# A change to a kernel

A Trainium2 kernel in Tile. Each change is traced through the code before it is run; then its result is given, and at the end why.

## The inputs

From the reference program:

~~~python
D_MODEL = 1024
BATCH = 1
SEQ = 256
DEPTH = 2
HEAD_DIM = 64
ROPE_THETA = 10000.0
A_Q_HEADS = 8
A_KV_HEADS = 2
A_WINDOW = 128
A_BLOCK = 128
B_Q_HEADS = 8
B_Q_RANK = 256
B_IDX_HEADS = 8
B_IDX_DIM = HEAD_DIM
B_TOPK_MAX = 256
B_QBLOCK = 128
C_HEADS = 16
C_BLOCK = 256
C_TOPK = 3
C_QCHUNK = 16
D_FF = 4 * D_MODEL
N_EVEN = (DEPTH + 1) // 2
N_ODD = DEPTH // 2
DN_ALPHA = (2 * DEPTH) ** 0.25
DN_BETA = (8 * DEPTH) ** -0.25
LN_EPS = 1e-5
RMS_EPS = 1e-6
AB_WIDTHS = (A_Q_HEADS * HEAD_DIM, A_KV_HEADS * HEAD_DIM, A_KV_HEADS * HEAD_DIM,
             B_Q_RANK, HEAD_DIM, HEAD_DIM, B_IDX_DIM, B_IDX_HEADS)
AB_IN_WIDTH = sum(AB_WIDTHS)
AB_MIX_WIDTH = (A_Q_HEADS + B_Q_HEADS) * HEAD_DIM
C_WIDTH = C_HEADS * HEAD_DIM
kernel_name = "hybrid_swa_dsa_moba_deepnorm_adaln"
_drawn_inputs = setup_inputs
def setup_inputs(seed: int = 0) -> dict:
    key = jax.random.key(seed)
    ks = jax.random.split(key, 20)
    f32 = jnp.float32
    n = lambda k, shp, s: jax.random.normal(k, shp, f32) * s
    D = D_MODEL
    return {
        "x": n(ks[0], (BATCH, SEQ, D), 1.0),
        "c": n(ks[1], (BATCH, D), 1.0),
        "positions": jnp.broadcast_to(jnp.arange(SEQ, dtype=jnp.int32)[None, :], (BATCH, SEQ)),
        "ab_w_in": n(ks[2], (N_EVEN, D, AB_IN_WIDTH), D ** -0.5),
        "ab_q_norm": 1.0 + n(ks[3], (N_EVEN, B_Q_RANK), 0.02),
        "ab_w_uq": n(ks[4], (N_EVEN, B_Q_RANK, B_Q_HEADS * HEAD_DIM), B_Q_RANK ** -0.5),
        "ab_w_uiq": n(ks[5], (N_EVEN, B_Q_RANK, B_IDX_HEADS * B_IDX_DIM), B_Q_RANK ** -0.5),
        "ab_sinks": n(ks[6], (N_EVEN, A_Q_HEADS), 1.0),
        "ab_w_out": n(ks[7], (N_EVEN, AB_MIX_WIDTH, D), AB_MIX_WIDTH ** -0.5 * DN_BETA),
        "c_w_in": n(ks[8], (N_ODD, D, 3 * C_WIDTH), D ** -0.5),
        "c_w_out": n(ks[9], (N_ODD, C_WIDTH, D), C_WIDTH ** -0.5 * DN_BETA),
        "ada_w": n(ks[10], (DEPTH, 2, D, 3 * D), 0.1 * D ** -0.5),
        "ada_b": n(ks[11], (DEPTH, 2, 3 * D), 0.02),
        "ln_g": 1.0 + n(ks[12], (DEPTH, 2, D), 0.02),
        "ln_b": n(ks[13], (DEPTH, 2, D), 0.02),
        "mlp_w1": n(ks[14], (DEPTH, D, D_FF), D ** -0.5),
        "mlp_w2": n(ks[15], (DEPTH, D_FF, D), D_FF ** -0.5 * DN_BETA),
    }
def setup_inputs(seed=0):
    import zlib
    import numpy as np
    out = dict(_drawn_inputs(seed))
    spreads = {}
    factors = {'ab_q_norm': 8.0, 'ab_sinks': 8.0}
    for name, (base, spread) in spreads.items():
        noise = np.random.default_rng([zlib.crc32(name.encode()), seed]).standard_normal(out[name].shape)
        drawn = base * np.exp(spread * noise) if base else spread * noise
        out[name] = __import__('jax').numpy.asarray(drawn.astype(out[name].dtype))
    for name, factor in factors.items():
        out[name] = (out[name] * factor).astype(out[name].dtype)
    return out
~~~

## The kernel

This version passes the check below. Parts that the changes do not touch are left out, as marked.

~~~python
import math
from contextlib import ExitStack, contextmanager
import numpy as np
import concourse.bass as bass
import concourse.mybir as mybir
import concourse.tile as tile
from concourse._compat import with_exitstack
from concourse.masks import make_identity
F32 = mybir.dt.float32
BF16 = mybir.dt.bfloat16
F32R = mybir.dt.float32r
I32 = mybir.dt.int32
AF = mybir.ActivationFunctionType
ALU = mybir.AluOpType
P = 128
D = 1024
KT = 8
NB = 2
HD = 64
ALPHA = 4 ** 0.25
LN_EPS = 1e-5
RMS_EPS = 1e-6
NEG = -1e38
SENT = -2e38
BIG = 3e38
NTOP = 64
IW_SCALE = 8 ** -0.5 * 64 ** -0.5
S_ADAB, S_LNG, S_LNB, S_QN, S_SINK, S_INV, S_C, S_END = 0, 96, 128, 160, 162, 170, 202, 210
NRAW = 4
NSPLIT = 6
SPLITS_LATER, ADA_LATER, ROWS_LATER = 200, 300, 0
LATER = {("ci", 0, 0): -1000, ("ci", 0, 1): -1000, ("w2", 0, 15, 0): -300, ("w2", 0, 15, 1): -300, ("co", 1, 1): -300, ("wo", 2, 0): 400, ("ada", 1, 6): 600, ("ada", 1, 7): 600, "cM1": 30, "cO011": -300, "cO100": 100, "wO000": 60, "wO100": 120, "wO101": 60, "wO110": -40, "wY10": -80}
BEHIND = {("w1", 0, 1, 0): "moments0", ("w1", 0, 1, 1): "norm0", ("w2", 0, 0, 0): "norm0",
          **{("ci", j, part): "norm" for j in (2, 3) for part in range(2)}}
X_STEPS = ({8: 4, 9: 4}, 13), ({i: 1 for i in range(3, 11)}, 12)
DIRECT = {("ada", 0, 8): "wh", ("ada", 0, 9): "wh", ("ada", 0, 10): "wl", ("ada", 0, 11): "wl", ("ada", 1, 0): "wh", ("ada", 1, 1): "wl"}
BESIDE = {"a0": [2, 2, 2, 2], "a1": [2, 2, 2, 2], "b0": [2, 2, 0, 0], "b1": [1, 1, 1, 1], "c10": [3, 1, 1, 1]}
def cw_parts(value, bits, count):
    parts, rest = [], value
    for _ in range(count):
        e = math.floor(math.log2(abs(rest)))
        q = 2.0 ** (e - bits + 1)
        c = math.floor(rest / q) * q
        parts.append(c)
        rest -= c
    return parts
@with_exitstack
def trunk(ctx: ExitStack, tc, c, x, pos, small, ln, ada, w_g, w_g1, w_uq, w_out, c_in, c_out, w1, w2, out):
    nc = tc.nc
    const = ctx.enter_context(tc.tile_pool(name="const", bufs=1))
    wp = ctx.enter_context(tc.tile_pool(name="wp", bufs=NRAW))
    sp = ctx.enter_context(tc.tile_pool(name="sp", bufs=NSPLIT))
    hp = ctx.enter_context(tc.tile_pool(name="hp", bufs=1))
    work = ctx.enter_context(tc.tile_pool(name="work", bufs=1))
    psum = ctx.enter_context(tc.tile_pool(name="psum", bufs=1, space=bass.MemoryType.PSUM))
    def pa(name):
        return psum.tile([P, 512], F32, name=name, tag="a", bufs=2)
    def pb(name):
        return psum.tile([P, 512], F32, name=name, tag="b", bufs=2)
    def pc(name):
        return psum.tile([P, 512], F32, name=name, tag="c", bufs=2)
    def pd(name):
        return psum.tile([P, 512], F32, name=name, tag="d", bufs=2)
    def col(shape, name, bufs=4, dtype=F32):
        return work.tile(shape, dtype, name=name, tag=name, bufs=bufs)
    def by_tensor(key):
        return key[0] == "ada" and (key[1] == 0 and key[2] >= 8 or key[1] == 1 and key[2] < 6)
    @contextmanager
    def later(n):
        if not n:
            yield
            return
        at = tc.cur_priority
        tc.cur_priority = at + n
        yield
        tc.cur_priority = at + (tc.cur_priority - at - n)
    def ada_ss(i):
        return [("ada", i, k) for k in range(8)]
    def ada_g(i):
        return [("ada", i, 8 + j) for j in range(4)]
    plan = [tuple(int(n) if n.isdigit() else n for n in key.split("_")) for key in (
        "g_0 g1_0 ada_0_2 ada_0_3 g_1 g1_1 ada_0_4 ada_0_5 g_2 g1_2 ada_0_6 ada_0_7 g_3 g1_3 "
        "uq ada_0_8 ada_0_9 ada_0_10 ada_0_11 ada_1_0 ada_1_1 wo_0 ada_1_2 wo_1 ada_1_3 ada_1_4 "
        "ada_1_5 wo_2 wo_3 ada_1_6 ada_1_7"
    ).split()]
    def mlp_plan(l, more, room):
        more, p = list(more), [("w1", l, 0)]
        for i in range(16):
            p += [("w1", l, j) for j in {13: (14, 15), 14: ()}.get(i, (i + 1,)) if j < 16] + [("w2", l, i)]
            take = room[i]
            p += more[:take]
            more = more[take:]
        assert not more
        return p
    plan += mlp_plan(0, ada_g(1) + ada_ss(2) + ada_g(2) + ada_ss(3)[:6], [0, 0] + 6 * [2] + 2 * [1] + 4 * [2] + [0, 0])
    plan += [("ci", j) for j in range(8)] + ada_ss(3)[6:7] + [("ci", 8), ("ci", 9)] + ada_ss(3)[7:] + [("ci", 10), ("ci", 11)]
    plan += [("co", j) for j in range(4)]
    plan += mlp_plan(1, ada_g(3), [0, 0] + 4 * [1] + 10 * [0])
    place = {key: i for i, key in enumerate(plan)}
    source = {"ada": lambda i, o: ada[i, o], "g": lambda k: w_g[k], "g1": lambda k: w_g1[k], "uq": lambda: w_uq,
              "wo": lambda j: w_out[j], "ci": lambda j: c_in[j], "co": lambda j: c_out[j],
              "w1": lambda l, i: w1[l, i], "w2": lambda l, i: w2[l, i]}
    firsts = []
    raw, parts, state = {}, {}, {"next": 0, "taken": 0, "half": 0, "critical": None, "rows": None, "copied": None, "columns": None}
    def direct():
        return sum(key[0] in ("g", "g1") or key in DIRECT for key in plan[state["taken"]:state["next"] + 1])
    def fill():
        while state["next"] < len(plan) and state["next"] < state["taken"] + NRAW + direct():
            key = plan[state["next"]]
            src = source[key[0]](*key[1:])
            if key[0] in ("g", "g1"):
                cuts, tag = ((0, 712, 1424), "wl") if key[0] == "g" else ((0, 1024), "wh")
                parts[key] = []
                for lo, hi in zip(cuts, cuts[1:]):
                    t = sp.tile([P, 1024], F32, name="w_" + key[0], tag=tag)[:, :hi - lo]
                    nc.sync.dma_start(t, src[:, lo:hi])
                    parts[key].append(t)
                state["next"] += 1
                if key == ("g1", 0):
                    load_early(1)
                continue
            if key in DIRECT:
                parts[key] = [sp.tile([P, 1024], F32, name="w_ada", tag=DIRECT[key]) for _ in range(2)]
                for j, t in enumerate(parts[key]):
                    nc.sync.dma_start(t, src[:, j * D:(j + 1) * D])
                state["next"] += 1
                continue
            t = wp.tile([P, 2048], F32, name="w_" + "_".join(map(str, key)), tag="w")
            if key[:2] == ("ada", 0) and key[2] < 8:
                for j in range(2):
                    nc.sync.dma_start(t[:, j * D:(j + 1) * D], src[:, j * D:(j + 1) * D])
            else:
                nc.sync.dma_start(t[:, :src.shape[1]], src)
            raw[key] = t
            state["next"] += 1
    def split(dh, dl, src, eng=nc.vector):
        state["cast"] = nc.scalar.copy(dh, src)
        return eng.tensor_sub(dl, src, dh.bitcast(F32))
    def take():
        key = plan[state["taken"]]
        w = raw.get(key)
        if key in DIRECT:
            ada_rows(key, parts[key])
        elif w is None:
            pass
        elif key[0] == "uq":
            parts[key] = [w[:, :1024], w[:, 1024:]]
        elif by_tensor(key):
            with later(ROWS_LATER):
                ada_rows(key, [w[:, :D], w[:, D:]])
        elif key[0] == "ada":
            j = state["half"]
            with later(LATER.get(key, ADA_LATER)):
                state["half"] = ada_product(key, j, w[:, j * D:(j + 1) * D])
            if state["half"]:
                return
        else:
            cuts = (0, 1024, 2048)
            parts[key] = []
            for part, (lo, hi) in enumerate(zip(cuts, cuts[1:])):
                if key in (("w1", 0, 0), ("w1", 1, 0), ("w2", 0, 15)):
                    wh, wl = (work.tile([P, 1024], F32R, name=n, tag="q4", bufs=5) for n in ("wh", "wl"))
                elif key in (("wo", 0), ("co", 0)):
                    if lo == 0:
                        wide = [t.rearrange("p k q -> p (k q)") for t in new_hT()]
                    wh, wl = wide[0][:, lo:hi], wide[1][:, lo:hi]
                elif key == ("ci", 0):
                    if lo == 0:
                        wh, wl = (work.tile([P, 1040], F32R, name=n, tag="vv", bufs=2)[:, :1024] for n in ("wh", "wl"))
                    else:
                        wh = sp.tile([P, 1024], F32R, name="wh", tag="wh")
                        wl = work.tile([P, 6, 256], F32R, name="wl", tag="keys").rearrange("p a k -> p (a k)")[:, :1024]
                else:
                    wh = sp.tile([P, 1024], F32R, name="wh", tag="wh")[:, :hi - lo]
                    wl = sp.tile([P, 1024], F32R, name="wl", tag="wl")[:, :hi - lo]
                half = (*key, part)
                with later(LATER.get(half, SPLITS_LATER)):
                    state["split"] = split(wh, wl, w[:, lo:hi], nc.gpsimd if key[0] == "wo" else nc.vector)
                    behind(BEHIND.get(half), state["split"])
                if key[0] == "wo":
                    behind("exp", state["cast"])
                if half == ("w2", 0, 15, 1):
                    state["early"] = state["cast"]
                if key in (("ci", 0), ("ci", 1)):
                    firsts.append((state["cast"], state["split"]))
                parts[key].append((wh, wl))
        state["taken"] += 1
        fill()
    def beside(count=1):
        while count > 0 and state["taken"] < len(plan):
            key = plan[state["taken"]]
            if key[0] != "ada" and key not in [("wo", j) for j in range(4)]:
                break
            count -= (key[0] == "ada") * (1 + by_tensor(key))
            take()
    def need(key):
        while place[key] >= state["taken"]:
            take()
        if by_tensor(key):
            ada_columns()
            ada_end()
        return parts.get(key)
    def ahead(count):
        while count and state["taken"] < len(plan):
            if plan[state["taken"]][0] != "ada":
                count -= 1
            take()
    def mm3(ps, a, b, start, stop):
        return [nc.tensor.matmul(ps, a[0], b[0], start=start, stop=False),
                nc.tensor.matmul(ps, a[0], b[1], start=False, stop=False),
                nc.tensor.matmul(ps, a[1], b[0], start=False, stop=stop)]
    crow = work.tile([1, 1040], F32, name="crow", tag="vv", bufs=2)[:, :D]
    nc.sync.dma_start(crow, c)
    sm = const.tile([P, S_END], F32, name="sm")
    nc.sync.dma_start(sm, small)
    posi = const.tile([P, NB], I32, name="posi")
    nc.sync.dma_start(posi, pos)
    early = {}
    def load_early(k):
        for j in range(2):
            early[k, j] = work.tile([P, D], F32, name="early", tag="q4", bufs=5)
            nc.sync.dma_start(early[k, j], ada[0, k, :, j * D:(j + 1) * D])
    xt = []
    for b in range(NB):
        t = const.tile([P, D], F32, name=f"x{b}")
# ... lines 226 to 229 left out
    ones = work.tile([1, 1040], F32, name="ones", tag="vv", bufs=2)[:, :P]
    nc.gpsimd.memset(ones, 1.0)
    cB = const.tile([P, D], F32, name="cB")
# ... lines 233 to 236 left out
    cT = const.tile([P, KT], F32, name="cT")
    nc.scalar.activation(cT, sm[:, S_C:S_C + KT], AF.Silu)
    ident = const.tile([P, P], F32, name="ident")
    make_identity(nc, ident)
    four = const.tile([P, 1], F32, name="four")
    nc.vector.tensor_reduce(out=four, in_=ident[:, ::32], op=ALU.add, axis=mybir.AxisListType.X)
    identb = const.tile([P, P], BF16, name="identb")
    nc.gpsimd.tensor_copy(identb, ident)
    mA = const.tile([P, 256], F32, name="mA")
    mC = const.tile([P, 256], F32, name="mC")
# ... lines 247 to 254 left out
    sel = const.tile([24, KT, P], BF16, name="sel")
# ... lines 256 to 259 left out
    mhalf = const.tile([P, 1], F32, name="mhalf")
    nc.gpsimd.memset(mhalf, -0.5)
    def rsqrt(dst, src):
        state["pow"] = nc.gpsimd.tensor_tensor(out=dst, in0=src, in1=mhalf, op=ALU.pow)
    nsink = const.tile([P, 8], F32, name="nsink")
    nc.gpsimd.tensor_scalar(nsink, sm[:, S_SINK:S_SINK + 8], -1.0, None, op0=ALU.mult)
    mods = [const.tile([P, 24], F32, name=f"mod{i}") for i in range(4)]
    facA = [const.tile([P, KT], F32, name=f"facA{i}") for i in range(4)]
    facB = [const.tile([P, KT], F32, name=f"facB{i}") for i in range(4)]
    def ada_bias(key, j):
        _, i, o = key
        ch = o + 8 * j if o < 8 else 2 * o + j
        return mods[i][:, ch:ch + 1], sm[:, S_ADAB + 24 * i + ch:S_ADAB + 24 * i + ch + 1]
    def ada_product(key, j, w):
        junk = work.tile([P, D], BF16, name="junk", tag="junk", bufs=1)
        m, bias = ada_bias(key, j)
        state[key, j] = nc.vector.tensor_tensor_reduce(out=junk, in0=w, in1=cB, scale=1.0, scalar=bias,
                                                       op0=ALU.mult, op1=ALU.add, accum_out=m)
        if key[0] == "ada" and key[1:] in ((1, 6), (1, 7)):
            lates.append(state[key, j])
        if j == 1:
            ada_factors(key)
        return 1 - j
    lates = []
    def behind(what, m):
        if what in state:
            tc.add_manual_dep(m.ins, state[what].ins.name, mybir.DependencyInfo(
                mybir.DependencyClass.NoSync, mybir.DependencyReason.DATA))
    def in_turn(m):
        behind("turn", m)
        state["turn"] = m
    def ada_rows(key, w):
        ada_columns()
        ps = pa("ps_ada")
        for k in range(KT):
            g = slice(32 * (k % 4), 32 * (k % 4 + 1))
            in_turn(nc.tensor.matmul(ps[g, :256], cT[:, k:k + 1].to_broadcast([P, 32]),
                                     w[k // 4][:, 256 * (k % 4):256 * (k % 4 + 1)], start=k < 4, stop=k >= 4))
        state["rows"] = key, ps
    def ada_copy():
        ada_end()
        if state["rows"] is None:
            return
        (key, ps), state["rows"] = state["rows"], None
        rows = work.tile([P, 512], F32, name="adarows", tag="r2", bufs=8)[:, :256]
        behind("exp", nc.scalar.copy(rows, ps[:, :256]))
        state["copied"] = key, ps, rows
    def ada_columns():
        ada_end()
        ada_copy()
        if state["copied"] is None:
            return
        (key, ps, rows), state["copied"] = state["copied"], None
        for j in range(2):
            in_turn(nc.tensor.matmul(ps[:, 256 + j:257 + j], rows[:, j * P:(j + 1) * P], four, start=True, stop=True))
        state["columns"] = key, ps
    def ada_end():
        if state["columns"] is None:
            return
        (key, ps), state["columns"] = state["columns"], None
        _, i, o = key
        a, z, step = (o, o + 9, 8) if o < 8 else (2 * o, 2 * o + 2, 1)
        behind("least", nc.vector.tensor_add(mods[i][:, a:z:step], ps[:, 256:258],
                                             sm[:, S_ADAB + 24 * i + a:S_ADAB + 24 * i + z:step]))
        ada_factors(key)
# ... lines 325 to 341 left out
    def row_bcast(cols, name):
# ... lines 343 to 351 left out
        rows = work.tile([24, P], BF16, name="bcrows", tag="bcrows", bufs=2)
        nc.scalar.copy(rows, ps[:24, :P])
        r = const.tile([P, D], F32, name=name, tag=name, bufs=1)
# ... lines 355 to 360 left out
    def gate_row(i):
        need(("ada", i, 11))
        gc = col([P, KT], "gcol", 2)
        nc.vector.tensor_scalar_add(gc, mods[i][:, 16:24], 1.0)
        return row_bcast(gc, "gateB")
    def ln_rows(i):
        t = [const.tile([P, D], F32, name=n, tag=n, bufs=1) for n in ("lngB", "lnbB")]
        for j in range(2):
            nc.sync.dma_start(t[j], ln[j, i:i + 1].to_broadcast([P, D]))
        return t
    def new_hT():
        return [hp.tile([P, KT, 256], F32R, name=n, tag=n) for n in ("hTh", "hTl")]
    def modulate(src, b, i, hT):
        for h in range(2):
# ... lines 375 to 378 left out
            t = work.tile([P, 4, P], F32, name="h32", tag="r2", bufs=8)
# ... lines 380 to 389 left out
    def project(ps, hT, b, pieces, n=512):
        per = KT // 4
        for k in range(KT):
            wh, wl = need(pieces[k // 4])[k // per % 2]
            s = slice((k % per) * n, (k % per + 1) * n)
            q = slice(b * P, (b + 1) * P)
            mm3(ps[:, :n], (hT[0][:, k, q], hT[1][:, k, q]), (wh[:, s], wl[:, s]), k == 0, k == KT - 1)
    def rope(src, heads, b, dsts, eng=nc.vector):
        t1 = work.tile([P, 8, HD], F32, name="rope1", tag="r2", bufs=8)[:, :heads]
        t2 = work.tile([P, 8, HD], F32, name="rope2", tag="r2", bufs=8)[:, :heads]
        cs = cosT[:, b:b + 1, :].to_broadcast([P, heads, HD])
        lo = sinT[:, b:b + 1, :32].to_broadcast([P, heads, 32])
        hi = sinT[:, b:b + 1, 32:].to_broadcast([P, heads, 32])
        eng.tensor_mul(t1, src, cs)
        eng.tensor_mul(t2[:, :, :32], src[:, :, 32:], lo)
        eng.tensor_mul(t2[:, :, 32:], src[:, :, :32], hi)
        for d, view in dsts:
            state["vector"] = eng.tensor_add(d, view(t1), view(t2))
    plain = lambda t: t
    def evac(ps, n=512):
        t = work.tile([P, 512], F32, name="evac", tag="r2", bufs=8)
        nc.scalar.copy(t[:, :n], ps[:, :n])
        return t
    def heads_of(t):
        return t.rearrange("p (h d) -> p h d", d=HD)
    def to_T(srcs, dst):
        ps = pc("ps_T")
        for j, s in enumerate(srcs):
            nc.tensor.transpose(ps[:, j * P:(j + 1) * P], s, ident)
        for d, rows in dst:
            nc.scalar.copy(d[rows], ps[rows, :len(srcs) * P].rearrange("p (n q) -> p n q", q=P))
    def attend(b, qT, kT, vv, mask, y, apart, sinks, side=""):
# ... lines 422 to 426 left out
        for p0 in (0, 2):
            pv = pd("ps_pv")
            for half in range(2):
                ada_copy()
                pipe.append(half_step(b, p0, half, qT, kT, vv, mask, y, heads, head, sinks, negm, pv))
                advance()
                count = next(room)
                beside(count) if count else ada_columns()
                yield
    pipe = []
    def advance():
        for s in pipe[::-1]:
            if next(s, pipe) is pipe:
                pipe.remove(s)
    def drain():
        while pipe:
            advance()
    def half_step(b, p0, half, qT, kT, vv, mask, y, heads, head, sinks, negm, pv):
        nk = P * (b + 1)
        ps = pb("ps_s")
        pr = work.tile([P, 2, 256], F32, name="prob", tag="prob", bufs=3)
# ... lines 448 to 463 left out
        flat = work.tile([P, 512], F32, name="probT", tag="probT", bufs=2)[:, :2 * nk]
# ... lines 465 to 486 left out
        nc.vector.tensor_mul(yv, pv[:, :, :, :64], den.to_broadcast([P, 2, 2, HD]))
    def together(*gens):
        gens = list(gens)
        while gens:
            for g in list(gens):
                if next(g, gens) is gens:
                    gens.remove(g)
    def y_half(y, yT, h):
        ps = pc("ps_yT")
        for j in range(4):
            nc.tensor.transpose(ps[:, j * P:(j + 1) * P], y[:, (4 * h + j) * P:(4 * h + j + 1) * P], ident)
        t = evac(ps)
        split(yT[0][:, 4 * h:4 * h + 4], yT[1][:, 4 * h:4 * h + 4], t.rearrange("p (n q) -> p n q", q=P))
    def new_yT(b):
        hi = work.tile([P, KT, P], F32R, name="yTh", tag="q4", bufs=5)
        if b == 0:
            return hi, work.tile([P, KT, P], F32R, name="yTl", tag="q4", bufs=5)
        lo = work.tile([P, 1040], F32R, name="yTl", tag="vv", bufs=2)[:, :D]
        return hi, lo.rearrange("p (n q) -> p n q", n=KT)
    def out_part(ps, yT, key, kq, start, stop):
        halves = need(key)
        for k in range(4):
            wh, wl = halves[k // 2]
            s = slice((k % 2) * 512, (k % 2 + 1) * 512)
            kt = 4 * kq + k
            mm3(ps, (yT[0][:, kt], yT[1][:, kt]), (wh[:, s], wl[:, s]), start and k == 0, stop and k == 3)
    def new_z():
        return work.tile([P, D], F32, name="z", tag="w4", bufs=2), col([P, 2, 6], "stats")
    def residual(b, h, ps, gB, zst):
        z, st = zst
        s = slice(h * 512, (h + 1) * 512)
        m = nc.vector.tensor_mul(z[:, s], ps, gB[:, s])
        nc.vector.scalar_tensor_tensor(z[:, s], in0=xt[b][:, s], scalar=ALPHA, in1=z[:, s], op0=ALU.mult, op1=ALU.add)
        return m, nc.vector.bn_stats(st[:, h], z[:, s])
    def moments(st):
        mv = col([P, 2], "mv")
        nc.vector.bn_aggr(mv, st.rearrange("p a s -> p (a s)"))
        rs = col([P, 1], "rs")
        state["moments"] = nc.vector.tensor_scalar_add(rs, mv[:, 1:2], LN_EPS)
        rsqrt(rs, rs)
        return mv, rs
    def norm(b, zst):
        z, st = zst
        mv, rs = moments(st)
        state["moments%d" % b] = state["moments"]
        for h in range(2):
            s = slice(h * 512, (h + 1) * 512)
            m = nc.vector.tensor_scalar(z[:, s], z[:, s], mv[:, 0:1], rs, op0=ALU.subtract, op1=ALU.mult)
            state["norm"] = state["norm%d" % b] = m
    def new_x(zs, gb):
        for b in range(NB):
            for h in range(2):
                s = slice(h * 512, (h + 1) * 512)
                behind("vector", nc.vector.tensor_mul(xt[b][:, s], zs[b][0][:, s], gb[0][:, s]))
                yield
                behind("vector", nc.vector.tensor_add(xt[b][:, s], xt[b][:, s], gb[1][:, s]))
                yield
    def renew(finish, gb, i):
        need(("ada", i, 7))
        zs = [new_z() for b in range(NB)]
        hT = new_hT()
# ... lines 548 to 561 left out
    xT = [work.tile([P, 4, 256], F32, name=f"xT{h}", tag="w4", bufs=2) for h in range(2)]
# ... lines 563 to 567 left out
    def group(ps, b, k, hk, s):
        w = need(("g", k // 2))[k % 2]
        nc.tensor.matmul(ps[b][:, :s.stop - s.start], hk[:, b * P:(b + 1) * P], w[:, s], start=k == 0, stop=k == KT - 1)
    for k in range(KT):
        if k < 2:
            for j in range(2):
                ada_product(("ada", 0, k), j, early[k, j])
        else:
            need(("ada", 0, k))
        if k == 0:
            h32 = hp.tile([P, KT, 256], F32, name="h32", tag="hTh")
# ... lines 579 to 590 left out
    posf = const.tile([P, NB], F32, name="posf")
    m = nc.vector.tensor_copy(posf, posi)
    tc.add_manual_dep(m.ins, state[("ada", 0, 1), 1].ins.name, mybir.DependencyInfo(
        mybir.DependencyClass.NoSync, mybir.DependencyReason.DATA))
    ang = const.tile([P, NB, 32], F32, name="ang")
    for b in range(NB):
        nc.vector.tensor_scalar_mul(ang[:, b], sm[:, S_INV:S_INV + 32], posf[:, b:b + 1])
    kk = const.tile([P, NB, 32], F32, name="kk")
# ... lines 599 to 605 left out
    cosT = const.tile([P, NB, HD], F32, name="cosT")
    sinT = const.tile([P, NB, HD], F32, name="sinT")
# ... lines 608 to 614 left out
    warm = const.tile([P, 1], F32, name="warm")
    nc.scalar.activation(warm, cosT[:, 0, :1], AF.Exp)
    acc, g0 = g0, work.tile([P, 1040], F32, name="g0", tag="vv", bufs=2)
# ... lines 618 to 622 left out
    pair = work.tile([P, 4, 256], F32, name="pair", tag="pair")
    mB, cqT = pair[:, :2], pair[:, 2:]
    keys = work.tile([P, 6, 256], F32, name="keys", tag="keys")
# ... lines 626 to 629 left out
    iw = work.tile([P, NB, 8], F32, name="iw")
    vB = work.tile([P, NB, 65], F32, name="vB")
    vA = work.tile([P, NB, 2, 65], F32, name="vA")
    nc.gpsimd.memset(vB[:, :, 64:], 1.0)
    nc.gpsimd.memset(vA[:, :, :, 64:], 1.0)
    for b in range(NB):
        t = g0[b]
        sq = work.tile([P, D], BF16, name="junk", tag="junk", bufs=1)
        ss = col([P, 1], "ss")
        nc.vector.tensor_tensor_reduce(out=sq[:, :256], in0=t[:, :256], in1=t[:, :256], scale=1.0, scalar=0.0,
                                       op0=ALU.mult, op1=ALU.add, accum_out=ss)
        nc.vector.tensor_scalar(ss, ss, 1.0 / 256, RMS_EPS, op0=ALU.mult, op1=ALU.add)
        rsqrt(ss, ss)
        cqn = work.tile([P, 256], F32, name="cqn", tag="prob2", bufs=2)
        nc.vector.tensor_scalar_mul(cqn, t[:, :256], ss)
        ps = pc("ps_cq")
        for j in range(2):
            nc.tensor.transpose(ps[:, j * P:(j + 1) * P], cqn[:, j * P:(j + 1) * P], ident)
        for j in range(2):
            nc.scalar.activation(cqT[:, j, b * P:(b + 1) * P], ps[:, j * P:(j + 1) * P], AF.Copy,
                                 scale=sm[:, S_QN + j:S_QN + j + 1])
    for b in range(NB):
        t = g0[b]
        q = slice(b * P, (b + 1) * P)
        kd = work.tile([P, 4, 2, HD], F32, name="kd", tag="r2", bufs=8)[:, :2]
        rope(t[:, 256:512].rearrange("p (a t d) -> p a t d", a=2, t=2)[:, :, 0, :], 2, b,
             [(kd[:, :, 0], plain), (kd[:, :, 1], plain)])
        ps = pc("ps_kd")
        for j in range(2):
            nc.tensor.transpose(ps[:, j * P:(j + 1) * P], kd[:, j].rearrange("p a d -> p (a d)"), ident)
        for half in range(2):
            rows = slice(half * HD, (half + 1) * HD)
            nc.scalar.copy(ikT[half][rows, q], ps[rows, P:2 * P])
        for half in range(2):
            rows = slice(half * HD, (half + 1) * HD)
            nc.scalar.copy(bkT[half][rows, q], ps[rows, :P])
        nc.gpsimd.tensor_copy(vB[:, b, :64], t[:, 320:384])
        nc.vector.tensor_scalar_mul(iw[:, b], t[:, 448:456], IW_SCALE)
    def q4(name):
        return work.tile([P, 4, 256], F32, name=name, tag="q4", bufs=5)
    def to_qT(qf, dst, b):
        n = P // len(dst)
        to_T([qf[:, j * P:(j + 1) * P] for j in range(4)],
             [(d[:, :, b * P:(b + 1) * P], slice(i * n, (i + 1) * n)) for i, d in enumerate(dst)])
    iqT, aqT = q4("iqT"), q4("aqT")
    bqT = work.tile([P, 1040], F32, name="bqT", tag="vv", bufs=2)[:, :1024].rearrange("p (n q) -> p n q", n=4)
    hf = lambda t: t.rearrange("p (h q) d -> p h q d", h=2)
    def b_queries(which, b):
        ps = pa("ps_uq")
        q = slice(b * P, (b + 1) * P)
        for k in range(2):
            w = need(("uq",))[k]
            nc.tensor.matmul(ps, cqT[:, k, q], w[:, which * 512:which * 512 + 512], start=k == 0, stop=k == 1)
        return ps
    def b_rope(ps, dst, b):
        qr = work.tile([P, 8, HD], F32, name="qr", tag="r2", bufs=8)
        rope(heads_of(ps), 8, b, [(qr, plain)])
        to_qT(qr.rearrange("p h d -> p (h d)"), dst, b)
    def a_rope(ps, b):
        qr = work.tile([P, 4, 2, HD], F32, name="qr", tag="r2", bufs=8)
        rope(heads_of(ps), 8, b, [(qr.rearrange("p q h d -> p h q d"), hf)])
        to_qT(qr.rearrange("p q h d -> p (q h d)"), [aqT], b)
    def a_krope(t, b):
        kr = work.tile([P, 8, HD], F32, name="kr", tag="r2", bufs=8)
        rope(heads_of(t[:, :P]), 2, b, [(kr[:, :2], plain)])
        nc.vector.tensor_copy(vA[:, b, :, :64], heads_of(t[:, P:256]))
        ps = pc("ps_T")
        nc.tensor.transpose(ps[:, :P], kr[:, :2].rearrange("p h d -> p (h d)"), ident)
        for half in range(2):
            rows = slice(half * HD, (half + 1) * HD)
            nc.scalar.copy(akT[half][rows, b * P:(b + 1) * P], ps[rows, :P])
    def index(b):
        nk = P * (b + 1)
        m = mC[:, P:] if b == 0 else mC
        sc = work.tile([P, 256], F32, name="score", tag="prob2", bufs=2)
        first = True
        for p0 in (0, 2):
            for half in range(2):
                ps = pb("ps_i")
                rl = work.tile([P, 2, 256], F32, name="rl", tag="prob", bufs=3)
                for j in range(2):
                    nc.tensor.matmul(ps[:, j * 256:j * 256 + nk], iqT[:, p0 + j, b * P:(b + 1) * P],
                                     ikT[half][:, :nk], start=True, stop=True)
                nc.scalar.activation(rl[:, :, :nk], ps.rearrange("p (j k) -> p j k", j=2)[:, :, :nk], AF.Relu)
                for j in range(2):
                    hd = 2 * (p0 + j) + half
                    nc.vector.scalar_tensor_tensor(sc[:, :nk], in0=rl[:, j, :nk], scalar=iw[:, b, hd:hd + 1],
                                                   in1=(m if first else sc[:, :nk]), op0=ALU.mult, op1=ALU.add)
                    first = False
        return sc
    def select(b, sc):
        nk = P * (b + 1)
        m = mC[:, P:] if b == 0 else mC
        for r in range(NTOP // 8):
            mx = col([P, 8], "mx")
            nc.vector.max(out=mx, in_=sc[:, :nk])
            nc.vector.match_replace(out=sc[:, :nk], in_to_replace=mx, in_values=sc[:, :nk], imm_value=SENT)
            if r % 2 and r < NTOP // 8 - 1:
                yield
        nc.vector.scalar_tensor_tensor(mB[:, b, :nk], in0=m, scalar=SENT, in1=sc[:, :nk], op0=ALU.add, op1=ALU.subtract)
    ys = [work.tile([P, D], F32, name=f"y{b}", tag="w4", bufs=2) for b in range(NB)]
    def a_prep(b):
        a_krope(ak[b], b)
        a_rope(aq[b], b)
    def a_side(b):
        yield from attend(b, aqT, lambda p, half: akT[half], lambda kb, hd: vA[:, kb, hd // 4], mA[:, P:] if b == 0 else mA,
                          ys[b][:, :512], True, True, "a%d" % b)
    def b_side(b):
        yield from attend(b, bqT, lambda p, half: bkT[half], lambda kb, hd: vB[:, kb], mB[:, b, :P * (b + 1)], ys[b][:, 512:],
                          False, False, "b%d" % b)
    scores = [None, None]
    def index_keys(b):
        scores[b] = index(b)
    def steps(*todo):
        for f, *args in todo:
            with later(LATER.get(names[f] + str(args[0]), 0)):
                f(*args)
            yield
    def iq(b):
        b_rope(b_queries(1, b), [iqT], b)
    def bq(b):
        b_rope(b_queries(0, b), [bqT], b)
    a_prep(0)
    iq(0)
    iq(1)
    with later(40):
        for b in range(NB):
            bq(b)
    picks = {}
    def pick(b):
        if b not in picks:
            picks[b] = select(b, scores[b])
        next(picks[b], None)
    todo = {"i": index_keys, "q": bq, "s": pick, "a": a_prep, "k": iq}
    names = {f: n for n, f in todo.items()}
    st = ["a0", "i0 a1 i1 s0", "a1", "s0 s0 s0 s1", "b0", "b1"]
    side = lambda n: (a_side if n[0] == "a" else b_side)(int(n[1]))
    ops = lambda t: steps(*[(todo[n[0]], int(n[1])) for n in t.split()])
    together(side(st[0]), ops(st[1]))
    together(side(st[2]), ops(st[3]))
    def mixed_out(ys, name, i, first, second, under_first, under_second, after):
        yT, accs, zs, got = [None, None], {}, {}, {}
        got["ln"] = ln_rows(i)
        def step(s):
            op, *n = s
            b = int(n[0]) if n else 0
            if op in todo:
                with later(LATER.get(s, 0)):
                    todo[op](b)
            if op == "Y":
                if n[1] == "0":
                    yT[b] = new_yT(b)
                with later(LATER.get(name[0] + s, 0)):
                    y_half(ys[b], yT[b], int(n[1]))
                if n[1] == "1":
                    zs[b] = new_z()
            elif op == "O":
                h, kq = int(n[1]), int(n[2])
                if (b, h) not in accs:
                    accs[b, h] = pa("ps_out")
                need((name, 2 * h + kq))
                with later(LATER.get(name[0] + s, 0)):
                    out_part(accs[b, h], yT[b], (name, 2 * h + kq), kq, kq == 0, kq == 1)
            elif op == "G":
                with later(LATER.get(name[0] + s, 0)):
                    got["gate"] = gate_row(i)
            elif op == "R":
                with later(LATER.get(name[0] + s, 0)):
                    residual(b, int(n[1]), accs[b, int(n[1])], got["gate"], zs[b])
            elif op == "N":
                with later(LATER.get(name[0] + s, 0)):
                    norm(b, zs[b])
            elif op == "M":
                if b == 0:
                    need(("ada", i + 1, 7))
                    got["h"] = new_hT()
                with later(LATER.get(name[0] + s, -100)):
                    modulate(zs[b][0], b, i + 1, got["h"])
        def go(todo):
            for group in todo.split("|"):
                for s in group.split():
                    step(s)
                yield
        together(first, go(under_first))
        together(second, go(under_second))
        while lates:
            behind("least", lates.pop())
        drain()
        together(go(after))
        def rest():
            step("M1")
            return new_x([zs[0], zs[1]], got["ln"])
        return got["h"], rest
    hT, rest = mixed_out(ys, "wo", 0, side(st[4]), side(st[5]),
                         "s1 Y00 | s1 | s1 O000 Y10 | O100",
                         "G | | Y01 O001 R00",
                         "O010 O011 R01 N0 Y11 | M0 O101 | O110 R10 | O111 R11 | N1")
    def mlp(l, hT, rest, rows):
        held = l == 0
        steps, at = X_STEPS[l]
        acc = [[(pd if b else pa)("ps_m2") for h in range(2)] for b in range(NB)]
        us = {}
        def first(i):
            halves = need(("w1", l, i))
            ps = pb("ps_m1")
            for f in range(2):
                for k in range(KT):
                    wh, wl = halves[k // 4]
                    s = slice((k % 4) * 256 + f * P, (k % 4) * 256 + (f + 1) * P)
                    mm3(ps[:, f * 256:(f + 1) * 256], (wh[:, s], wl[:, s]), (hT[0][:, k], hT[1][:, k]), k == 0, k == KT - 1)
            r = work.tile([P, 512], F32, name="relu", tag="r2", bufs=8)
            uh = work.tile([P, 512], F32R, name="uh", tag="r2", bufs=8)
            ul = work.tile([P, 512], F32R, name="ul", tag="r2", bufs=8)
            m = nc.scalar.activation(r, ps, AF.Relu)
            if held and i == 15:
                behind("early", m)
            nc.scalar.activation(r, r, AF.Square)
            state["vector"] = split(uh, ul, r)
            us[i] = uh, ul
        def first_tokens(i, b):
            halves = need(("w1", l, i))
            q = slice(b * P, (b + 1) * P)
            ps = pb("ps_m1")[:, :256]
            for k in range(KT):
                wh, wl = halves[k // 4]
                s = slice((k % 4) * 256, (k % 4 + 1) * 256)
                mm3(ps, (hT[0][:, k, q], hT[1][:, k, q]), (wh[:, s], wl[:, s]), k == 0, k == KT - 1)
            r = work.tile([P, 512], F32, name="relu", tag="r2", bufs=8)
            if b == 0:
                us[i] = [work.tile([P, 512], F32R, name=n, tag="r2", bufs=8) for n in ("uh", "ul")]
            nc.scalar.activation(r[:, :256], ps, AF.Relu)
            pt = pc("ps_u")
            for f in range(2):
                nc.tensor.transpose(pt[:, f * P:(f + 1) * P], r[:, f * P:(f + 1) * P], ident)
            nc.scalar.activation(r[:, 256:], pt[:, :256], AF.Square)
            split(*(u.rearrange("p (f t) -> p f t", f=2)[:, :, q] for u in us[i]),
                  r[:, 256:].rearrange("p (f t) -> p f t", f=2))
        def second(i, b, h):
            halves = need(("w2", l, i))
            for f in range(2):
                s = slice(f * 256 + b * P, f * 256 + (b + 1) * P)
                wh, wl = halves[f]
                o = slice(h * 512, (h + 1) * 512)
                for m in mm3(acc[b][h], (us[i][0][:, s], us[i][1][:, s]), (wh[:, o], wl[:, o]),
                             i == 0 and f == 0, i == 15 and f == 1):
                    if i > 13 or b and i == 13:
                        behind("last", m)
                        state["last"] = m
        need(("w1", l, 1))
        for i in range(2):
            first_tokens(i, 0)
        more = rest()
        for i in range(2):
            first_tokens(i, 1)
        for i in range(16):
            if i >= 1:
                need(("w2", l, i - 1))
            if held and i == 15:
                need(("w2", l, i))
                ahead(2)
            if i > 1:
                first(i)
            if held and i == 15:
                for cast, low in firsts:
                    behind("cast", cast)
                behind("vector", firsts[0][1])
            if i == at:
                gB, gb = rows()
            for _ in range(steps.get(i, 0)):
                next(more)
            if i < 15:
                need(("w1", l, i + 1))
            if 1 <= i < 15:
                for b in range(NB):
                    for h in range(2):
                        if not (b and i == 14):
                            second(i - 1, b, h)
        need(("w2", l, 15))
        def finish(b, zst):
            for i in range(14 - b, 15) if held or not b else ():
                for h in range(2):
                    second(i, b, h)
            for h in range(2):
                for i in range(13, 16) if b and not held else (15,):
                    second(i, b, h)
                m, done = residual(b, h, acc[b][h], gB, zst)
                behind("firsts" if held and b else None if held else "done", m)
                state["done"] = done
        return finish, gb
    finish, gb = mlp(0, hT, rest, lambda: (gate_row(1), ln_rows(1)))
    hT, more = renew(finish, gb, 2)
    ys = [work.tile([P, D], F32, name=f"y{b}", tag="w4", bufs=2) for b in range(NB)]
    def c_project(g, got):
        qT = q4("cqT_")
        kT = [q4("ckT_"), work.tile([P, 4 + 2 * g, 256], F32, name="ckT_", tag=("pair", "keys")[g])[:, :4]]
        for half in range(2):
            nc.gpsimd.memset(kT[half][(1 - half) * HD:(2 - half) * HD], 0.0)
        vv = work.tile([P, 1040], F32, name="vv", tag="vv", bufs=2)
        vv = vv.rearrange("p (b h e) -> p b h e", b=NB, h=8)
        got += [qT, kT, vv]
        nc.gpsimd.memset(vv[:, :, :, 64:], 1.0)
        def products(part, b):
            ps = (pd if g == 0 and b else pa)("ps_c")
            project(ps, hT, b, [("ci", 6 * g + 2 * part), ("ci", 6 * g + 2 * part + 1)])
            if part == 2:
                nc.scalar.copy(vv[:, b, :, :64], heads_of(ps))
            else:
                b_rope(ps, ([qT], kT)[part], b)
        for part, b in ([(0, 0), (1, 0), (0, 1), (1, 1)] if g == 0 else [(0, 0), (0, 1), (1, 0), (1, 1)]) + [(2, 0), (2, 1)]:
            products(part, b)
            if b == 1:
                ahead(1)
            if g == 0 and (part, b) != (0, 0):
                for _ in range(2):
                    next(more, None)
            yield
    def c_attend(g, got, blocks=range(NB)):
        qT, kT, vv = got
        for b in blocks:
            yield from attend(b, qT, lambda p, half: kT[half][:, p], lambda kb, hd: vv[:, kb, hd], mC[:, P:] if b == 0 else mC,
                              ys[b][:, g * 512:(g + 1) * 512], False, False, "c%d%d" % (g, b))
    got = [[], []]
    together(c_project(0, got[0]))
    together(c_attend(0, got[0]), c_project(1, got[1]))
    hT, rest = mixed_out(ys, "co", 2, c_attend(1, got[1], [0]), c_attend(1, got[1], [1]),
                         "| | Y00 | | O000 | | Y10",
                         "G | O100 | Y01 O001 R00 | O010 | O011 R01 | N0",
                         "Y11 O101 O110 R10 O111 R11 N1 M0")
    finish, gb = mlp(1, hT, rest, lambda: (gate_row(3), ln_rows(3)))
    zs = [new_z() for b in range(NB)]
    for b in range(NB):
        finish(b, zs[b])
        z = zs[b][0]
        mv, rs = moments(zs[b][1])
        for s in (slice(0, 512), slice(512, D)):
            nc.vector.scalar_tensor_tensor(z[:, s], in0=z[:, s], scalar=mv[:, 0:1], in1=gb[0][:, s],
                                           op0=ALU.subtract, op1=ALU.mult)
        cuts = (0, 512, 768, D) if b else (0, 512, D)
        for q, lo, hi in zip((nc.sync, nc.scalar, nc.sync), cuts, cuts[1:]):
            nc.vector.scalar_tensor_tensor(xt[b][:, lo:hi], in0=z[:, lo:hi], scalar=rs, in1=gb[1][:, lo:hi],
                                           op0=ALU.mult, op1=ALU.add)
            q.dma_start(out[b * P:(b + 1) * P, lo:hi], xt[b][:, lo:hi])
def _ktiles(w, cols):
    k = w.shape[0] // P
    return w[:, cols].reshape(k, P, -1).transpose(1, 0, 2).reshape(P, -1)
def _layout(a):
    arrs = {}
    arrs["c"] = a["c"]
    arrs["x"] = a["x"][0]
    arrs["pos"] = a["positions"][0].reshape(NB, P).T
    lane = lambda v: v.reshape(-1, P).T
    small = [lane(a["ada_b"].reshape(-1)), lane(a["ln_g"].reshape(-1)), lane(a["ln_b"].reshape(-1)),
             lane(a["ab_q_norm"][0]), np.broadcast_to(a["ab_sinks"], (P, 8)),
             np.broadcast_to((10000.0 ** (-np.arange(0, HD, 2, dtype=np.float32) / np.float32(HD))).astype(np.float32)[None], (P, 32)),
             lane(a["c"].reshape(-1))]
    arrs["ln"] = np.stack([a["ln_g"].reshape(4, D), a["ln_b"].reshape(4, D)])
    arrs["small"] = np.concatenate(small, axis=1)
    aw = a["ada_w"].reshape(4, D, 3 * D).transpose(0, 2, 1)
    pairs = [c for k in range(8) for c in (k, 8 + k)] + list(range(16, 24))
    arrs["ada"] = aw.reshape(4, 24, P, D)[:, pairs].reshape(4, 12, 2, P, D).transpose(0, 1, 3, 2, 4).reshape(4, 12, P, 2 * D)
    for i, o in [(0, o) for o in range(8, 12)] + [(1, o) for o in range(6)]:
        m = a["ada_w"].reshape(4, D, 24, P)[i][:, pairs[2 * o:2 * o + 2]].reshape(D, 2 * P)
        arrs["ada"][i, o] = _ktiles(m, slice(None))
    w = a["ab_w_in"][0]
    halves = lambda m: np.stack([m[:, :m.shape[1] // 2], m[:, m.shape[1] // 2:]])
    arrs["w_g"] = np.concatenate([w[:, 768:], w[:, 512:768]], axis=1).reshape(4, 2, P, 712).transpose(0, 2, 1, 3).reshape(4, P, -1)
    arrs["w_g1"] = _ktiles(w, slice(0, 512)).reshape(P, 4, 1024).transpose(1, 0, 2)
    arrs["w_uq"] = _ktiles(np.concatenate([a["ab_w_uq"][0], a["ab_w_uiq"][0]], axis=1), slice(None))
    proj = lambda m, n: np.concatenate([halves(_ktiles(m, slice(s, s + 512))) for s in n])
    arrs["w_out"] = proj(a["ab_w_out"][0], (0, 512))
    arrs["c_in"] = proj(a["c_w_in"][0], (0, 1024, 2048, 512, 1536, 2560))
    arrs["c_out"] = proj(a["c_w_out"][0], (0, 512))
    arrs["w1"] = np.stack([np.stack([_ktiles(m, slice(256 * i, 256 * i + 256)) for i in range(16)]) for m in a["mlp_w1"]])
    arrs["w2"] = a["mlp_w2"].reshape(2, 16, 2, P, D).transpose(0, 1, 3, 2, 4).reshape(2, 16, P, 2 * D)
    return {k: np.ascontiguousarray(v) for k, v in arrs.items()}
def kernel(**inputs):
    import concourse.bacc as bacc
    from concourse.bass_utils import run_bass_kernel_spmd as run
    arrs = _layout({k: np.asarray(v) for k, v in inputs.items()})
    nc = bacc.Bacc("TRN2", target_bir_lowering=False, num_devices=1)
    args = {k: nc.dram_tensor(f"in_{k}_dram", v.shape, mybir.dt.from_np(v.dtype), kind="ExternalInput").ap()
            for k, v in arrs.items()}
    o = nc.dram_tensor("out_0_dram", (NB * P, D), F32, kind="ExternalOutput").ap()
    with tile.TileContext(nc) as tc:
        trunk(tc, out=o, **args)
    r = run(nc, [{f"in_{k}_dram": v for k, v in arrs.items()}], core_ids=[0])
    return r.results[0]["out_0_dram"].reshape(1, NB * P, D)
~~~

## The check

Each version is built for the chip and then run in the instruction-level simulator with its race detector on. The run must end, and the outputs must be finite and agree with the reference within bounds. A version can fail by a data race, a semaphore race, a deadlock, NaN or inf, wrong values, a read of memory that it has not written, or a refusal by the build. The simulator fills memory that was never written with NaN and refuses most reads of bytes that still belong to an earlier tile. Tile gives a tile its slot at its first write; tiles of one tag take their slots in the order in which the code first writes them, while other ready work may be reordered; a deadlock over slots is found when the kernel is built. The race detector takes semaphore waits and drains, with what follows from them, as order. Queue order serves between TensorE's matmuls and transposes, except in the row-tile case below; on another engine it does not order a compute instruction's write after an earlier compute instruction's read, whatever the distance. It also counts as data races, when nothing orders them, two engines on one PSUM bank and 32-partition quadrant, reads included; two matmuls from different row tiles of one tiling mode into one bank and quadrant; and two Pool instructions in which different Q7 cores both read or both write the same 16 partitions, the cores being counted from each operand's start partition. A wait on an engine's compute instruction covers its earlier compute instructions. Most reads of SBUF or PSUM bytes last written under another tensor's name are refused, padding included.

## Change 1, to the kernel above

~~~diff
--- before.py
+++ after.py
@@ -1,5 +1,6 @@
 import math
 from contextlib import ExitStack, contextmanager
+from itertools import islice
 import numpy as np
 import concourse.bass as bass
 import concourse.mybir as mybir
@@ -29,7 +30,7 @@
 NRAW = 4
 NSPLIT = 6
 SPLITS_LATER, ADA_LATER, ROWS_LATER = 200, 300, 0
-LATER = {("ci", 0, 0): -1000, ("ci", 0, 1): -1000, ("w2", 0, 15, 0): -300, ("w2", 0, 15, 1): -300, ("co", 1, 1): -300, ("wo", 2, 0): 400, ("ada", 1, 6): 600, ("ada", 1, 7): 600, "cM1": 30, "cO011": -300, "cO100": 100, "wO000": 60, "wO100": 120, "wO101": 60, "wO110": -40, "wY10": -80}
+LATER = {("ci", 0, 0): -1000, ("ci", 0, 1): -1000, ("w2", 0, 15, 0): -300, ("w2", 0, 15, 1): -300, ("co", 1, 1): -300, ("wo", 2, 0): 400, ("ada", 1, 6): 600, ("ada", 1, 7): 600, "cM1": 30, "cV": 150, "cO011": -300, "cO100": 100, "wO000": 60, "wO100": 120, "wO101": 60, "wO110": -40, "wY10": -80}
 BEHIND = {("w1", 0, 1, 0): "moments0", ("w1", 0, 1, 1): "norm0", ("w2", 0, 0, 0): "norm0",
           **{("ci", j, part): "norm" for j in (2, 3) for part in range(2)}}
 X_STEPS = ({8: 4, 9: 4}, 13), ({i: 1 for i in range(3, 11)}, 12)
@@ -790,6 +791,9 @@
                 need((name, 2 * h + kq))
                 with later(LATER.get(name[0] + s, 0)):
                     out_part(accs[b, h], yT[b], (name, 2 * h + kq), kq, kq == 0, kq == 1)
+            elif op == "V":
+                with later(LATER[name[0] + s]):
+                    next(held)
             elif op == "G":
                 with later(LATER.get(name[0] + s, 0)):
                     got["gate"] = gate_row(i)
@@ -950,9 +954,10 @@
                               ys[b][:, g * 512:(g + 1) * 512], False, False, "c%d%d" % (g, b))
     got = [[], []]
     together(c_project(0, got[0]))
-    together(c_attend(0, got[0]), c_project(1, got[1]))
+    held = c_project(1, got[1])
+    together(c_attend(0, got[0]), islice(held, 5))
     hT, rest = mixed_out(ys, "co", 2, c_attend(1, got[1], [0]), c_attend(1, got[1], [1]),
-                         "| | Y00 | | O000 | | Y10",
+                         "V | | Y00 | | O000 | | Y10",
                          "G | O100 | Y01 O001 R00 | O010 | O011 R01 | N0",
                          "Y11 O101 O110 R10 O111 R11 N1 M0")
     finish, gb = mlp(1, hT, rest, lambda: (gate_row(3), ln_rows(3)))
~~~

### Trace

1. Hunks in order.
   - Import of `islice`: Python only.
   - `LATER` gains `"cV": 150`: a priority shift only.
   - `step` gains op `V`, which runs `next(held)` under that shift.
   - `held = c_project(1, got[1])`, and `islice(held, 5)` replaces the full generator beside `c_attend(0, ...)`.
   - The first plan string starts with `V`. The moved work is `products(2, 1)` for g=1 (a `pa` bank, a read of `hT`, a write of `vv[:, 1, :, :64]`) plus `ahead(1)`, which takes a weight key.

2. Does `islice` lose or repeat a step? For g=1 the list is (0,0),(0,1),(1,0),(1,1),(2,0),(2,1), with one yield each. The slice yields five, the last after (2,0). Its sixth `next` reports the end without touching `held`. `together` compares `next(g, gens) is gens` and removes it. The later `next(held)` runs (2,1) and `ahead(1)`, then stops at the sixth yield, so there is no StopIteration. Closed.

3. Do the names resolve? For `"V"`, `op, *n = s` gives n=[] and b=0. `op in todo` reads trunk's dict (i, q, s, a, k), because `go(todo)` shadows it only inside `go`. `name[0] + s` is "cV", which is present. `held = l == 0` is local to `mlp`; `mixed_out` never assigns `held`, so it sees trunk's generator. The "wo" call has no V. `c_project` receives trunk's `got[1]` as its own parameter; the dict `got` in `mixed_out` is separate.

4. Which `hT` does the held step read? `project(ps, hT, b, ...)` looks up trunk's `hT` when it runs. The assignment `hT, rest = mixed_out(...)` happens only on return, so V still sees the tiles from `renew`.

5. Can those tiles be replaced before V? Tags hTh/hTl have one slot, and taking ("co", 0) calls `new_hT()`. The plan runs ... ci 8, ci 9, ada 3 7, ci 10, ci 11, co 0.
   - `ahead(1)` after (1,1) takes ada 3 7 and ci 10.
   - (2,0) needs ci 10 and 11, after which `taken` stands at co 0.
   - Attention calls `beside`, which breaks on any key that is neither "ada" nor "wo", so a room of 3 in c10 takes nothing.
   - `mixed_out` first calls `ln_rows`, which takes no key.
   - In V the matmuls on the old hT are traced first; then `ahead(1)` takes co 0.

   The split therefore writes the new tile after its readers, as a dependency. Closed.

6. Are ci 10 and 11 intact for the late read? Their halves fill four wh and four wl slots of six. co 0 uses the hT tags. co 1 comes only at `need` in O001, in the second string, after V. Tag order is unchanged, and nothing V needs waits on a tile traced after it.

7. Is vv block 1 written before its first read? Round one runs `c_attend(1, got[1], [0])`, then `go` runs group 0, which is V. Attention b=0 uses `nk = P * (b + 1)` = 128 keys. The PV loop is left out, but the printed key count and the `probT` width `2 * nk` cover one block only. `c_attend(1, got[1], [1])` starts in the second `together`, after V. Column 64 is set by the memset in the first step. qT and kT are complete from (1,1). The ScalarE write to block 1 does not overlap block 0.

8. Group alignment: the old string had seven groups, the first empty; the new one also has seven, the first being V. Y00 stays in the third.

9. PSUM tag a: (2,0) and then (2,1) take the two slots. `accs[0, 0]` is first written at O000, later in code, and needs the (2,0) tile, which its copy to vv releases. The held matmul is later in priority, yet all it waits for is earlier work: the (1,1) bank released by its rope reads. No cycle. Attention uses tags b and d, and transposes use c. The Trainium skill's bank and quadrant rule is met by separate banks with Tile's waits.

10. Other tags: vv g=1 got its slot at its memset, before V. `new_yT(1)` at Y10 takes the g=0 slot, whose readers are traced earlier and depend on nothing in V. The q4 order is unchanged. V makes no r2 tile. The raw DMAs keep plan order; the one triggered by co 0's take only comes later.

11. Does `later(150)` leak? The generator's inner `later` blocks close before its yield, and the outer one restores on exit. No `behind` edge is added: co 0 is not in BEHIND, and its name is not "wo". Its update of `state["cast"]` is not read afterwards, since `held` in `mlp(1)` is False.

12. No fault was found. The riskiest access is the late read of the single-slot `hT` against ("co", 0)'s `new_hT()`. It is closed by the order of `products(part, b)` before `ahead(1)` and by the `break` in `beside`. Operands and arithmetic are unchanged. The forecast is a pass, with a small remainder for slot scheduling.

Verdict before the run: it passes the check (chance of passing: 92 in 100).

### Result

The version passed the check.

## Why change 1 passed

A near version read memory that it had not written, or went out of bounds:

~~~text
RuntimeError: Attempt to read data for sbuf tensor vv_3656 (id: 644) accessed memory that's potentially conflicting with
  - wh_3152 (line 170, id: 569)
~~~

From that version to this one:

~~~diff
--- before.py
+++ after.py
@@ -794,5 +794,5 @@
             elif op == "V":
                 with later(LATER[name[0] + s]):
-                    next(second)
+                    next(held)
             elif op == "G":
                 with later(LATER.get(name[0] + s, 0)):
@@ -955,6 +955,6 @@
     got = [[], []]
     together(c_project(0, got[0]))
-    second = c_project(1, got[1])
-    together(c_attend(0, got[0]), islice(second, 5))
+    held = c_project(1, got[1])
+    together(c_attend(0, got[0]), islice(held, 5))
     hT, rest = mixed_out(ys, "co", 2, c_attend(1, got[1], [0]), c_attend(1, got[1], [1]),
                          "V | | Y00 | | O000 | | Y10",
~~~

The easiest place to break was the name the `V` step advances. `step` sits inside `mixed_out(ys, name, i, first, second, ...)`, so a bare `second` there is the parameter, the attention generator `c_attend(1, got[1], [1])`. The passing line `next(held)` finds no `held` in `mixed_out` and reaches trunk's `held = c_project(1, got[1])`, whose sixth step runs `products(2, 1)` and with it `nc.scalar.copy(vv[:, b, :, :64], heads_of(ps))` for b=1. That rule is Python scoping, read from the code.

The near version differs only in this name. Its `next(second)` started attention for b=1 early, and nothing advanced the projection again after `islice(second, 5)`. Block 1 of the g=1 `vv`, apart from the column set by the memset, was never written. The message names `vv_3656` against `wh_3152`. That fits: the two `("ci", 0)` tiles of tag `"vv"` with `bufs=2` are named `wh` and `wl`, and the bytes still belonged to `wh`. That `vv_3656` is the g=1 tile is likely, not printed.

With `held`, block 1 is written in the first group of the first string, before the second `together` starts attention on it. The late read of `hT` also holds: `products(part, b)` is traced before `ahead(1)` takes `("co", 0)` and its `new_hT()`.

On a chip. No chip run of this version is shown, and a pass in the simulator leaves that open.

The trace in hindsight. Steps 3 and 7 decided it. Step 3 bound `held` to trunk's generator because `mixed_out` never assigns it. Step 7 placed the write of `vv` block 1 before `c_attend(1, got[1], [1])` starts. Step 2's count holds: five yields in the slice, the sixth from `V`. Step 12 called the `hT` read the riskiest access; the near run shows that the binding in step 3 broke more easily, though step 3 had closed it. Steps 7 and 9 leaned on partly left-out attention code; the pass settles for the simulator that block 1 is written before it is read, and the build settles that no slot cycle forms.

To carry over. When a generator's last step is moved into a nested function, check which object its name is bound to there, parameters included, and that the step which writes the tile is still run before the first read.
